# Input load split into four DMAs with a reordered first norm, and the final norm shared between VectorE, GpSimd and ScalarE

A Trainium2 kernel in raw Bass, reviewed for correctness before it was run.

## The reference

~~~python
import jax, jax.numpy as jnp
from jax import lax
import numpy as np
D_MODEL = 1024
BATCH = 1
SEQ = 256
DEPTH = 2
GRID_W = 64
CTX_LEN = 256
N_MIXERS = 3
MOD_CHUNKS = 6
NORM_EPS = 1e-6
SGU_CHUNK = 128
SGU_WIDTH = 2 * D_MODEL
SGU_GROUPS = 8
SGU_GROUP_DIM = SGU_WIDTH // SGU_GROUPS
POOL_WINDOWS = (2, 4, 8, 16)
POOL_WIDTH = D_MODEL
POOL_GROUPS = len(POOL_WINDOWS)
POOL_GROUP_DIM = POOL_WIDTH // POOL_GROUPS
HEAD_DIM = 128
N_Q_HEADS = D_MODEL // HEAD_DIM
N_KV_HEADS = 2
Q_PER_KV = N_Q_HEADS // N_KV_HEADS
AXIS_DIM = HEAD_DIM // 2
ROPE_THETA = 10000.0
ATTN_BLOCK = 128
PEER_HEADS = 8
PEER_KEYS = 128
PEER_EXPERTS = PEER_KEYS * PEER_KEYS
PEER_TOPK = 16
PEER_QDIM = 256
PEER_HALF = PEER_QDIM // 2
PEER_CHUNK = 128
kernel_name = 'hybrid_diffusion_sgu_pool_gqa_peer'
def _rmsnorm(x, gain):
    xf = x.astype(jnp.float32)
    y = xf * lax.rsqrt(jnp.mean(xf * xf, axis=-1, keepdims=True) + NORM_EPS)
    return (y * gain.astype(jnp.float32)).astype(x.dtype)
def _modulate(x, gain, shift, scale):
    return _rmsnorm(x, gain) * (1 + scale) + shift
def _gelu(x):
    return jax.nn.gelu(x, approximate=False)
def _sgu_mixer(h, w_in, v_gain, w_s, b_s, w_out):
    bsz, length, _ = h.shape
    z = _gelu(h @ w_in)
    u, v = z[..., :SGU_WIDTH], z[..., SGU_WIDTH:]
    v = _rmsnorm(v, v_gain).reshape(bsz, length // SGU_CHUNK, SGU_CHUNK, SGU_GROUPS, SGU_GROUP_DIM)
    sv = jnp.einsum('gpq,bnqgd->bnpgd', w_s, v) + b_s.T[:, :, None]
    return (u * sv.reshape(bsz, length, SGU_WIDTH)) @ w_out
def _pool_mixer(h, w_in, w_grp, scale, w_out):
    bsz, length, _ = h.shape
    z = (h @ w_in).astype(jnp.float32).reshape(bsz, length, POOL_GROUPS, POOL_GROUP_DIM)
    cs = jnp.concatenate([jnp.zeros_like(z[:, :1]), jnp.cumsum(z, axis=1)], axis=1)
    t = jnp.arange(length)[:, None]
    half = jnp.array(POOL_WINDOWS, dtype=jnp.int32)[None, :] // 2
    lo = jnp.clip(t - half, 0, length)
    hi = jnp.clip(t + half, 0, length)
    gidx = jnp.arange(POOL_GROUPS)[None, :]
    cnt = (hi - lo).astype(jnp.float32)[None, :, :, None]
    pooled = (cs[:, hi, gidx] - cs[:, lo, gidx]) / cnt - z
    y = jnp.einsum('blgc,gcd->blgd', pooled, w_grp.astype(jnp.float32)).reshape(bsz, length, POOL_WIDTH)
    y = (y * scale.astype(jnp.float32)).astype(h.dtype)
    return y @ w_out
def _axial_rope_tables(length):
    rows = length // GRID_W
    r, col = jnp.meshgrid(jnp.arange(rows), jnp.arange(GRID_W), indexing='ij')
    pos = jnp.stack([r.reshape(-1), col.reshape(-1)], axis=-1).astype(jnp.float32)
    freqs = ROPE_THETA ** (-jnp.arange(0, AXIS_DIM, 2, dtype=jnp.float32) / AXIS_DIM)
    ang = pos[:, :, None] * freqs
    return jnp.cos(ang), jnp.sin(ang)
def _apply_axial_rope(x, cos, sin):
    xf = x.astype(jnp.float32).reshape(*x.shape[:-1], 2, AXIS_DIM)
    x1, x2 = xf[..., :AXIS_DIM // 2], xf[..., AXIS_DIM // 2:]
    c = cos[None, :, None]
    s = sin[None, :, None]
    out = jnp.concatenate([x1 * c - x2 * s, x2 * c + x1 * s], axis=-1)
    return out.reshape(x.shape).astype(x.dtype)
def _attend(q, k, v):
    s = jnp.einsum('bqhgd,bkhd->bhgqk', q, k).astype(jnp.float32) * (HEAD_DIM ** -0.5)
    p = jax.nn.softmax(s, axis=-1).astype(v.dtype)
    return jnp.einsum('bhgqk,bkhd->bqhgd', p, v)
def _attn_mixer(h_lat, h_ctx, w_qkv, q_gain, k_gain, w_o, need_ctx):
    def project(h):
        b, l, _ = h.shape
        qkv = h @ w_qkv
        nq, nk = N_Q_HEADS * HEAD_DIM, N_KV_HEADS * HEAD_DIM
        q = _rmsnorm(qkv[..., :nq].reshape(b, l, N_Q_HEADS, HEAD_DIM), q_gain)
        k = _rmsnorm(qkv[..., nq:nq + nk].reshape(b, l, N_KV_HEADS, HEAD_DIM), k_gain)
        v = qkv[..., nq + nk:].reshape(b, l, N_KV_HEADS, HEAD_DIM)
        return q, k, v
    bsz, length, _ = h_lat.shape
    ctx_len = h_ctx.shape[1]
    q_lat, k_lat, v_lat = project(h_lat)
    q_ctx, k_ctx, v_ctx = project(h_ctx)
    cos, sin = _axial_rope_tables(length)
    q_lat = _apply_axial_rope(q_lat, cos, sin).reshape(bsz, length, N_KV_HEADS, Q_PER_KV, HEAD_DIM)
    k_lat = _apply_axial_rope(k_lat, cos, sin)
    keys = jnp.concatenate([k_lat, k_ctx], axis=1)
    vals = jnp.concatenate([v_lat, v_ctx], axis=1)
    qb = q_lat.reshape(bsz, length // ATTN_BLOCK, ATTN_BLOCK, N_KV_HEADS, Q_PER_KV, HEAD_DIM).swapaxes(0, 1)
    o = lax.map(lambda blk: _attend(blk, keys, vals), qb)
    y_lat = o.swapaxes(0, 1).reshape(bsz, length, N_Q_HEADS * HEAD_DIM) @ w_o
    y_ctx = None
    if need_ctx:
        qc = q_ctx.reshape(bsz, ctx_len, N_KV_HEADS, Q_PER_KV, HEAD_DIM)
        y_ctx = _attend(qc, k_ctx, v_ctx).reshape(bsz, ctx_len, N_Q_HEADS * HEAD_DIM) @ w_o
    return y_lat, y_ctx
def _peer(h, w_q, k1, k2, u_tab, v_tab):
    n_tok = h.shape[0]
    q = (h @ w_q).reshape(n_tok, PEER_HEADS, PEER_QDIM)
    s1 = jnp.einsum('thd,hnd->thn', q[..., :PEER_HALF], k1).astype(jnp.float32)
    s2 = jnp.einsum('thd,hnd->thn', q[..., PEER_HALF:], k2).astype(jnp.float32)
    v1, i1 = lax.top_k(s1, PEER_TOPK)
    v2, i2 = lax.top_k(s2, PEER_TOPK)
    cand = (v1[..., :, None] + v2[..., None, :]).reshape(n_tok, PEER_HEADS, PEER_TOPK * PEER_TOPK)
    cidx = (i1[..., :, None] * PEER_KEYS + i2[..., None, :]).reshape(n_tok, PEER_HEADS, PEER_TOPK * PEER_TOPK)
    best, pos = lax.top_k(cand, PEER_TOPK)
    eidx = jnp.take_along_axis(cidx, pos, axis=-1)
    gate = jax.nn.softmax(best, axis=-1).astype(h.dtype)
    def block(args):
        hc, ic, gc = args
        act = jnp.einsum('chkd,cd->chk', jnp.take(u_tab, ic, axis=0), hc)
        return jnp.einsum('chk,chkd->cd', _gelu(act) * gc, jnp.take(v_tab, ic, axis=0))
    nb = n_tok // PEER_CHUNK
    out = lax.map(block, (h.reshape(nb, PEER_CHUNK, -1),
                          eidx.reshape(nb, PEER_CHUNK, PEER_HEADS, PEER_TOPK),
                          gate.reshape(nb, PEER_CHUNK, PEER_HEADS, PEER_TOPK)))
    return out.reshape(n_tok, -1)
def setup_inputs(seed: int = 0) -> dict:
    key = jax.random.key(seed)
    ks = iter(jax.random.split(key, 32))
    def nrm(shape, scale):
        return jax.random.normal(next(ks), shape, jnp.float32) * scale
    d = D_MODEL
    n_sgu = len(range(0, DEPTH, N_MIXERS))
    n_pool = len(range(1, DEPTH, N_MIXERS))
    n_attn = len(range(2, DEPTH, N_MIXERS))
    qkv_w = (N_Q_HEADS + 2 * N_KV_HEADS) * HEAD_DIM
    return {
        'x': nrm((BATCH, SEQ, d), 1.0),
        'c': nrm((BATCH, d), 1.0),
        'ctx': nrm((BATCH, CTX_LEN, d), 1.0),
        'c_ctx': nrm((d,), 1.0),
        'ada_w': nrm((DEPTH, d, MOD_CHUNKS * d), 0.5 * d ** -0.5),
        'ada_b': nrm((DEPTH, MOD_CHUNKS * d), 0.02),
        'norm1_g': 1.0 + nrm((DEPTH, d), 0.05),
        'norm2_g': 1.0 + nrm((DEPTH, d), 0.05),
        'sgu_w_in': nrm((n_sgu, d, 2 * SGU_WIDTH), d ** -0.5),
        'sgu_v_gain': 1.0 + nrm((n_sgu, SGU_WIDTH), 0.05),
        'sgu_w_s': nrm((n_sgu, SGU_GROUPS, SGU_CHUNK, SGU_CHUNK), SGU_CHUNK ** -0.5),
        'sgu_b_s': 1.0 + nrm((n_sgu, SGU_GROUPS, SGU_CHUNK), 0.05),
        'sgu_w_out': nrm((n_sgu, SGU_WIDTH, d), SGU_WIDTH ** -0.5),
        'pool_w_in': nrm((n_pool, d, POOL_WIDTH), d ** -0.5),
        'pool_w_grp': nrm((n_pool, POOL_GROUPS, POOL_GROUP_DIM, POOL_GROUP_DIM), POOL_GROUP_DIM ** -0.5),
        'pool_scale': 1.0 + nrm((n_pool, POOL_WIDTH), 0.05),
        'pool_w_out': nrm((n_pool, POOL_WIDTH, d), POOL_WIDTH ** -0.5),
        'attn_w_qkv': nrm((n_attn, d, qkv_w), d ** -0.5),
        'attn_q_gain': 1.0 + nrm((n_attn, HEAD_DIM), 0.05),
        'attn_k_gain': 1.0 + nrm((n_attn, HEAD_DIM), 0.05),
        'attn_w_o': nrm((n_attn, N_Q_HEADS * HEAD_DIM, d), (N_Q_HEADS * HEAD_DIM) ** -0.5),
        'peer_w_q': nrm((DEPTH, d, PEER_HEADS * PEER_QDIM), d ** -0.5),
        'peer_k1': nrm((DEPTH, PEER_HEADS, PEER_KEYS, PEER_HALF), PEER_HALF ** -0.5),
        'peer_k2': nrm((DEPTH, PEER_HEADS, PEER_KEYS, PEER_HALF), PEER_HALF ** -0.5),
        'peer_u': nrm((DEPTH, PEER_EXPERTS, d), d ** -0.5),
        'peer_v': nrm((DEPTH, PEER_EXPERTS, d), PEER_HEADS ** -0.5),
        'final_gain': 1.0 + nrm((d,), 0.05),
    }
def reference(x, c, ctx, c_ctx, ada_w, ada_b, norm1_g, norm2_g, sgu_w_in, sgu_v_gain, sgu_w_s, sgu_b_s,
              sgu_w_out, pool_w_in, pool_w_grp, pool_scale, pool_w_out, attn_w_qkv, attn_q_gain, attn_k_gain,
              attn_w_o, peer_w_q, peer_k1, peer_k2, peer_u, peer_v, final_gain):
    bsz, seq, d = x.shape
    ctx_len = ctx.shape[1]
    x_lat, x_ctx = x, ctx
    for i in range(DEPTH):
        kind, j = i % N_MIXERS, i // N_MIXERS
        need_ctx = i < DEPTH - 1
        mod_lat = jnp.split((jax.nn.silu(c) @ ada_w[i] + ada_b[i])[:, None, :], MOD_CHUNKS, axis=-1)
        mod_ctx = jnp.split((jax.nn.silu(c_ctx) @ ada_w[i] + ada_b[i])[None, None, :], MOD_CHUNKS, axis=-1)
        h_lat = _modulate(x_lat, norm1_g[i], mod_lat[0], mod_lat[1])
        h_ctx = _modulate(x_ctx, norm1_g[i], mod_ctx[0], mod_ctx[1]) if (need_ctx or kind == 2) else None
        y_ctx = None
        if kind == 0:
            y_lat = _sgu_mixer(h_lat, sgu_w_in[j], sgu_v_gain[j], sgu_w_s[j], sgu_b_s[j], sgu_w_out[j])
            if need_ctx:
                y_ctx = _sgu_mixer(h_ctx, sgu_w_in[j], sgu_v_gain[j], sgu_w_s[j], sgu_b_s[j], sgu_w_out[j])
        elif kind == 1:
            y_lat = _pool_mixer(h_lat, pool_w_in[j], pool_w_grp[j], pool_scale[j], pool_w_out[j])
            if need_ctx:
                y_ctx = _pool_mixer(h_ctx, pool_w_in[j], pool_w_grp[j], pool_scale[j], pool_w_out[j])
        else:
            y_lat, y_ctx = _attn_mixer(h_lat, h_ctx, attn_w_qkv[j], attn_q_gain[j], attn_k_gain[j],
                                       attn_w_o[j], need_ctx)
        x_lat = x_lat + mod_lat[2] * y_lat
        if need_ctx:
            x_ctx = x_ctx + mod_ctx[2] * y_ctx
        f_lat_in = _modulate(x_lat, norm2_g[i], mod_lat[3], mod_lat[4]).reshape(bsz * seq, d)
        if need_ctx:
            f_ctx_in = _modulate(x_ctx, norm2_g[i], mod_ctx[3], mod_ctx[4]).reshape(bsz * ctx_len, d)
            f = _peer(jnp.concatenate([f_lat_in, f_ctx_in], axis=0), peer_w_q[i], peer_k1[i], peer_k2[i],
                      peer_u[i], peer_v[i])
            f_lat = f[:bsz * seq]
            x_ctx = x_ctx + mod_ctx[5] * f[bsz * seq:].reshape(bsz, ctx_len, d)
        else:
            f_lat = _peer(f_lat_in, peer_w_q[i], peer_k1[i], peer_k2[i], peer_u[i], peer_v[i])
        x_lat = x_lat + mod_lat[5] * f_lat.reshape(bsz, seq, d)
    return _rmsnorm(x_lat, final_gain)
_drawn_inputs = setup_inputs
def setup_inputs(seed=0):
    import zlib
    import numpy as np
    out = dict(_drawn_inputs(seed))
    spreads = {}
    factors = {'norm2_g': 2.966, 'sgu_v_gain': 4.01, 'sgu_b_s': 4.168, 'pool_scale': 4.04}
    for name, (base, spread) in spreads.items():
        noise = np.random.default_rng([zlib.crc32(name.encode()), seed]).standard_normal(out[name].shape)
        drawn = base * np.exp(spread * noise) if base else spread * noise
        out[name] = __import__('jax').numpy.asarray(drawn.astype(out[name].dtype))
    for name, factor in factors.items():
        out[name] = (out[name] * factor).astype(out[name].dtype)
    return out
~~~

## The kernel before

This version passed the check below.

Parts that the change does not touch are left out, as marked.

~~~python
from contextlib import ExitStack
import concourse.bass as bass
import numpy as np
from concourse import mybir
P = 128
D = 1024
KT = D // P
T = 256
TT = T // P
LAYERS = 2
CHUNKS = 6
EPS = 1e-6
SGU_W = 2048
SGU_FT = SGU_W // P
SGU_G = 8
HEADS = 8
KEYS = 128
TOPK = 16
HK = HEADS * TOPK
PG = 4
PAD = 8
EXP_TILES = KEYS
RAW = 4
BANKS = 4
HALF = 512
BAND = KEYS // 2
GRP = 8
NGRP = T // GRP
PAIRS = NGRP // 2
POOL_ORDER = [4, 5, 6, 7, 2, 3, 0, 1]
STREAM = [("w_v", 0, 16), ("w_u", 0, 16), ("w_out", 0, 16), ("w_q", 0, 16), ("u", 0, EXP_TILES), ("v", 0, EXP_TILES),
          ("p_in", 1, 8), ("p_out", 1, 8), ("w_q", 1, 16), ("u", 1, EXP_TILES), ("v", 1, EXP_TILES)]
BASE = {}
TOTAL = 0
# ... lines 35 to 37 left out
def build(nc, xt_d, c_d, ada_d, adab_d, n1_d, n2_d, fg_d, w_in_d, vg_d, ws_d, bs_d, w_out_d, p_in_d, p_grp_d,
# ... lines 39 to 41 left out
    ALU, ACT, AX = mybir.AluOpType, mybir.ActivationFunctionType, mybir.AxisListType
# ... lines 43 to 50 left out
    with ctx:
        def sb(name, shape, dt=fp32, at=None):
            return (at or ctx).enter_context(nc.sbuf_tensor(name, shape, dt))
        def sem(name):
            return ctx.enter_context(nc.semaphore(name))
        XT = sb("XT", [P, KT, T])
# ... lines 57 to 104 left out
        with ExitStack() as mix:
            UV = sb("UV", [P, 32, T], at=mix)
# ... lines 107 to 114 left out
            Z = sb("Z", [P, KT, PAD + T + PAD], at=mix)
# ... lines 116 to 134 left out
        with ExitStack() as tk:
            sb("under_topk", [P, 80 * T], at=tk)
            S = sb("S", [P, TT, 2 * HEADS, KEYS], at=tk)
# ... lines 138 to 141 left out
            C = sb("C", [P, HEADS, TOPK * TOPK], at=tk)
            M = sb("M", [P, HK // 2, TOPK], bf16, at=tk)
# ... lines 144 to 147 left out
            zsum = sb("zsum", [P, TT * HEADS], at=tk)
        with ExitStack() as rr:
            R = sb("R", [P, EXP_TILES, T], at=rr)
        with ExitStack() as oo:
            sb("under_otok", [P, 88 * T], at=oo)
            otok = sb("otok", [P, TT, D], at=oo)
        ring = [ctx.enter_context(nc.psum_tensor(f"ring{b}", [P, 512], fp32)) for b in range(BANKS)]
        O = [ctx.enter_context(nc.psum_tensor(f"O{b}", [P, 512], fp32)) for b in range(2)]
        O23 = ctx.enter_context(nc.psum_tensor("O23", [P, D], fp32))
        O += [O23[:, 0:HALF], O23[:, HALF:]]
        s_first = sem("s_first")
        s_bias = sem("s_bias")
        s_x = sem("s_x")
        s_keys = sem("s_keys")
        s_small = sem("s_small")
        s_const = sem("s_const")
        s_silu = sem("s_silu")
        s_ada = [sem(f"s_ada{x}") for x in range(4)]
        s_gates = [sem(f"s_gates{x}") for x in range(6)]
        s_front = [sem(f"s_front{x}") for x in range(16)]
        s_half = sem("s_half")
        s_hl = sem("s_hl")
        s_sum = sem("s_sum")
        s_query = sem("s_query")
        s_query_sum = sem("s_query_sum")
# ... lines 173 to 185 left out
        s_bank_v = sem("s_bank_v")
        s_res = sem("s_res")
        s_sq = sem("s_sq")
        s_ms = sem("s_ms")
        s_tot = sem("s_tot")
        s_std = sem("s_std")
        s_inv = sem("s_inv")
        s_rstd = sem("s_rstd")
        s_first_l = sem("s_first_l")
        s_unit = sem("s_unit")
        s_fraw = [sem(f"s_fraw{x}") for x in range(9)]
        s_gain = sem("s_gain")
        s_rooted = sem("s_rooted")
        s_xn = sem("s_xn")
        s_hf = sem("s_hf")
        s_hH = sem("s_hH")
        s_hin = sem("s_hin")
        s_vc = sem("s_vc")
        s_ssq = sem("s_ssq")
        s_vstd = sem("s_vstd")
        s_vn = sem("s_vn")
        s_mixed = sem("s_mixed")
        s_sv = sem("s_sv")
        s_gf = sem("s_gf")
        s_gH = sem("s_gH")
        s_gL = sem("s_gL")
        s_sc = sem("s_sc")
        s_scc = sem("s_scc")
# ... lines 214 to 229 left out
        s_vstep = sem("s_vstep")
        s_out = sem("s_out")
        block = ctx.enter_context(nc.Block())
        def pool_bank(n):
# ... lines 234 to 240 left out
        def modcol(layer, chunk, j=0, n=KT):
            at = (layer * CHUNKS + chunk) * KT + j
            return mod[:, at:at + n]
        wsn = sq[:, :, :].rearrange("p a b -> p (a b)").rearrange("p (c n) -> p c n", c=TT)
        MIX_AT = {3: (0, 1), 4: (2, 3), 5: (4, 5), 6: (6, 7), 8: (8, 9), 11: (10, 11), 13: (12, 13), 14: (14, 15)}
        HIGH_AT = {8: (0, 1), 9: (2, 3), 10: (4, 5), 11: (6, 7), 12: (8,), 13: (9, 10), 14: (11,), 15: (12, 13)}
        LOW_AT = {9: (0, 1), 10: (2, 3), 11: (4, 5), 12: (6, 7), 13: (8,), 14: (9, 10), 15: (11,)}
        bias_loads = [(adab[:, :], adab_d), (n1[:, :], n1_d)]
        small_loads = [(n2[:, :], n2_d), (fg[:, :], fg_d), (vg[:, :], vg_d), (ps[:, :], ps_d), (bs[:, :, :], bs_d),
                       (ws[:, :, :], ws_d)]
        BIAS, SMALL = 16 * len(bias_loads), 16 * len(small_loads)
        NORMS = 2 * LAYERS + 1
        ADA_FRONT, ADA_U0, ADA_V0, ADA_U1 = 2 * KT, 5 * KT, 6 * KT, 11 * KT
        ADA_U = (ADA_U0, ADA_U1)
        U_LOADS = (0, 2, 3, 4, 5, 6, 8, 9, 10, 11, 12, 13)
        U_ADA = (0, 1, 2, 4, 5, 6, 7, 8)
        OUT_LOADS = (6, 7, 9, 10, 11, 12)
        def gate_slot(m):
            return (m - ADA_FRONT + 2) % 6
        ADA_END = 12 * KT
        ADA_SLOTS = tuple(s for s in range(12) if s % 3 < 2)
        OUT_ADA = (1, 1, 1, 1, 1, 1, 0, 0, 1, 1, 0, 1, 1, 2, 0, 0)
        BLOCK_GROUPS = 3
        FRONT_RAW = range(3, 12)
        def raw_count(t):
            skipped = sum(x % RAW == t % RAW for x in FRONT_RAW)
            return 16 * (t // RAW + 1) - (16 * skipped if t >= FRONT_RAW.stop else 0)
        BLOCK_TILES = 4 * BLOCK_GROUPS
        V_LO, V_HI = BAND, 124
        W_V, W_U, W_OUT = BASE["w_v", 0], BASE["w_u", 0], BASE["w_out", 0]
        ACT_EVACS = 32
        QUERY_NARROW, QUERY_WIDE = 3, 13
        ACT_PER_LAYER = QUERY_NARROW + EXP_TILES
        SEARCH = BAND
        NARROW = 4
        WIDE_TILES = EXP_TILES - NARROW
        STEP_US = [1.71 + 1.32 * (n == 10) for n in range(23)]
        STEP_US += [2.38 + 1.5 * (n % 4 == 0) for n in range(16)] + [2.34, 2.34, 0.6, 2.9, 2.6] + [1.81, 2.5, 1.22] * 8 + [2.8]
        SUM_US, TILE_US, FIRST_SUM_US = 0.42, 2.84, 13.0
        SUMS_AFTER = {}
# ... lines 281 to 286 left out
        SUMS_REST = range(tile, BAND)
        GATE_UNIT = 2.0 ** 14
        HALVES = (0, BASE["p_in", 1] - BASE["u", 0])
        BY_POOL = (BASE["u", 0], BASE["u", 1] - SEARCH)
        WHOLE = (BASE["u", 0] + SEARCH, BASE["u", 1] + SEARCH - (BASE["p_in", 1] - BASE["u", 0] - SEARCH))
        @block.sync
        def _(sp):
# ... lines 294 to 308 left out
                if t in FRONT_RAW:
                    if t == FRONT_RAW[-1]:
                        sp.wait_ge(s_acc, 1)
                    sp.dma_start(front_raw[t - 3][:, :], stream_dram["w_v", 0][t]).then_inc(s_fraw[t - 3], 16)
                else:
                    if t >= RAW:
                        sp.wait_ge(s_pe, t - RAW + 1)
                    sp.dma_start(raw[t % RAW][:, :], stream_dram["w_v", 0][t]).then_inc(s_raw[t % RAW], 16)
            def load_ada_v(x, k):
                sp.wait_ge(s_acc, KT * x + (ADA_V0 + k - 3))
                sp.dma_start(ada_v[k % 4][:, :], ada_d[ds(KT * x + (ADA_V0 + k), 1)]).then_inc(s_ada[k % 4], 16)
            sp.dma_start(csT[:, :], c_d).then_inc(s_first, 16)
            sp.dma_start(XT[:, :, :], xt_d).then_inc(s_x, 16)
            for g in range(4):
                if g == 0:
                    load_gate(0)
                load_front(4 * g)
                load_front(4 * g + 1)
                load_gate(3 * g + (g == 0))
                load_front(4 * g + 2)
                load_front(4 * g + 3)
                if g:
                    load_gate(3 * g + 1)
                load_gate(3 * g + 2)
            for dst, src in small_loads:
# ... lines 334 to 386 left out
                    with sp.Fori(0, V_LO // 4) as i:
                        for s in range(4):
                            load(src, base, i, s)
                    with sp.Fori(0, (V_HI - V_LO) // 12) as x:
                        for s in range(12):
                            load(src, base, 3 * x + V_LO // 4, s)
                            if s in ADA_SLOTS:
                                load_ada_v(x, ADA_SLOTS.index(s))
                    done = V_HI
                with sp.Fori(done // 4, tiles // 4) as i:
                    for s in range(4):
                        load(src, base, i, s)
            for p in range(4):
                sp.wait_ge(s_hf, p + 1)
                sp.dma_start(out_d[:, 2 * p:2 * p + 2, :], hf[:, 2 * p:2 * p + 2, :]).then_inc(s_out, 16)
            sp.wait_ge(s_out, 64)
        @block.gpsimd
        def _(pool):
            pool.memset(ident[:, :], 0.0).then_inc(s_const, 1)
            pool.memset(mean_w[:, :], 1.0 / D).then_inc(s_const, 1)
            pool.memset(eps[:, :], EPS).then_inc(s_const, 1)
            pool.iota(iota[:, :], [[1, KEYS]], base=0, channel_multiplier=0,
                      allow_small_or_imprecise_dtypes=True).then_inc(s_const, 1)
            pool.wait_ge(s_const, 4)
            pool.affine_select(out=ident[:, :], in_=ident[:, :], compare_op=ALU.not_equal, fill=1.0, base=0,
                               pattern=[[-1, P]], channel_multiplier=1).then_inc(s_const, 1)
            def low_second(base, i, s, n=1, place=None):
                pool.wait_ge(s_h, 4 * i + (base + s + 1))
                nc.gpsimd.tensor_tensor(wL[s % RAW][:, HALF:], (place or raw[s % RAW])[:, HALF:],
                                        wH[s % RAW][:, HALF:].bitcast(fp32), ALU.subtract).then_inc(s_l1, n)
            def low_early(s, n=1):
                pool.wait_ge(s_h, W_OUT + s + 1)
                for at in range(0, D, 2 * P):
                    ins = nc.gpsimd.tensor_tensor(wL[s][:, at:at + 2 * P], raw[s][:, at:at + 2 * P],
                                                  wH[s][:, at:at + 2 * P].bitcast(fp32), ALU.subtract)
                ins.then_inc(s_l1, n)
            def low_out(i, s, n=1):
                pool.wait_ge(s_h, 4 * i + (W_OUT + s + 1))
                nc.gpsimd.tensor_tensor(wL[s][:, :], raw[s][:, :], wH[s][:, :].bitcast(fp32), ALU.subtract).then_inc(s_l1, n)
            def front_low(t):
                pool.wait_ge(s_h, t + 1)
                for at in (0, HALF):
                    src = front_raw[t - 3] if t in FRONT_RAW else raw[t % RAW]
                    nc.gpsimd.tensor_tensor(wL[t % RAW][:, at:at + HALF], src[:, at:at + HALF],
                                            wH[t % RAW][:, at:at + HALF].bitcast(fp32), ALU.subtract).then_inc(s_first_l, 1)
            def low_whole(base, i, s):
                pool.wait_ge(s_h, 4 * i + (base + s + 1))
                nc.gpsimd.tensor_tensor(wL[s % RAW][:, :], raw[s % RAW][:, :], wH[s % RAW][:, :].bitcast(fp32),
                                        ALU.subtract).then_inc(s_low_p, 1)
            for layer in range(LAYERS):
                base, end = (0, BASE["p_in", 1])[layer], BASE["u", layer]
                if layer == 0:
# ... lines 439 to 443 left out
                    low_out(0, 3)
                    with pool.Fori(1, 4) as i:
                        for s in range(4):
                            low_out(i, s)
                else:
                    for s in (2, 3):
                        low_second(base, 0, s)
                    pool.wait_ge(s_l1, BASE["w_q", 1] - HALVES[1])
                for t in range(16):
                    low_second(BASE["w_q", layer], 0, t, place=spare if t == 4 else None)
                with pool.Fori(0, SEARCH // 4) as i:
                    for s in range(4):
                        low_whole(end, i, s)
                if layer == 0:
                    low_second(BASE["p_in", 1], 0, 0)
                    low_second(BASE["p_in", 1], 0, 1)
                    pool.wait_ge(s_h, BASE["p_in", 1] + 3)
                    pool.wait_ge(s_acc, ADA_U1)
                    pool.dma_start(UV[:, 0:8, :], p_grp_d).then_inc(s_late, 16)
                    pool.wait_ge(s_pe, BASE["v", 0] + 116)
                    pool.dma_start(keys[:, 0], k1_d[1]).then_inc(s_late, 16)
                    pool.dma_start(keys[:, 1], k2_d[1]).then_inc(s_late, 16)
        @block.scalar
        def _(act):
            def split_high(base, i, s, place=None):
                act.wait_ge(s_raw[s % RAW], 16 * i + raw_count(base + s))
                nc.scalar.activation(wH[s % RAW][:, :], (place or raw[s % RAW])[:, :], ACT.Copy).then_inc(s_h, 1)
            def ahead(base, i, s):
                split_high(base, i, s + 3)
            def square(j):
                return nc.scalar.activation(sq[:, j, :], XT[:, j, :], ACT.Square).then_inc(s_sq, 1)
            def root(n):
                for tt in range(TT):
                    act.wait_ge(s_ms, TT * n + tt + 1)
                    nc.scalar.activation(std[:, tt:tt + 1], O[tt][:, 0:1], ACT.Sqrt, bias=eps[:, :]).then_inc(s_std, 1)
# ... lines 479 to 482 left out
            def norm(n):
                root(n)
                if n % 2:
                    split_high(BASE["w_q", n // 2], 0, 2)
                if n < NORMS - 1:
                    for k in range(KT):
                        high_h(n, k)
            def gated_high(f, count):
                act.wait_ge(s_gf, count)
                nc.scalar.activation(gH[:, f, :], UV[:, SGU_FT + f, :], ACT.Copy).then_inc(s_gH, 1)
            def warm():
                nc.scalar.activation(tick[:, 6:7], eps[:, :], ACT.Gelu)
            def warm_root():
                nc.scalar.activation(tick[:, 6:7], eps[:, :], ACT.Sqrt)
            for dst, src in bias_loads:
                act.dma_start(dst, src).then_inc(s_bias, 16)
            act.wait_ge(s_first, 16)
            nc.scalar.activation(csT[:, :], csT[:, :], ACT.Silu).then_inc(s_silu, 1)
            act.wait_ge(s_const, 5)
            warm_root()
            act.wait_ge(s_x, 16)
            for j in range(KT):
                square(j)
            split_high(W_V, 0, 0)
            root(0)
            def front_h(k):
                act.wait_ge(s_acc, 2 * k + 1)
                nc.scalar.activation(gs[:, 0, k:k + 1], modcol(0, 1, k, 1), ACT.Identity, scale=n1[:, k:k + 1],
                                     bias=adab[:, KT + k:KT + k + 1]).then_inc(s_gain, 1)
                act.wait_ge(s_rooted, k + 1)
                act.wait_ge(s_gain, 2 * k + 1)
                nc.scalar.activation(sq[:, k, :], sq[:, k, :], ACT.Copy, scale=gs[:, 0, k:k + 1]).then_inc(s_xn, 1)
                act.wait_ge(s_acc, 2 * k + 2)
                nc.scalar.activation(modcol(0, 0, k, 1), modcol(0, 0, k, 1), ACT.Identity,
                                     bias=adab[:, k:k + 1]).then_inc(s_gain, 1)
                act.wait_ge(s_gain, 2 * k + 2)
                high_h(0, k)
            def front_high(t):
                if t in FRONT_RAW:
                    act.wait_ge(s_fraw[t - 3], 16)
                    if t >= RAW:
                        act.wait_ge(s_pe, t - RAW + 1)
                    nc.scalar.activation(wH[t % RAW][:, :], front_raw[t - 3][:, :], ACT.Copy).then_inc(s_h, 1)
                else:
                    split_high(W_V, 0, t)
# ... lines 528 to 536 left out
            for x in range(2):
                nc.scalar.activation(cond[:, x * HALF:x * HALF + HALF], O[2 + x][:, :], ACT.Copy).then_inc(s_cond, 1)
            warm()
            for layer in range(LAYERS):
                if layer == 0:
# ... lines 542 to 563 left out
                    for t in range(16):
# ... lines 565 to 570 left out
                        act.wait_ge(s_pe, W_U + t + 1)
                        nc.scalar.activation(UV[:, t, :], ring[t % 4][:, 0:T], ACT.Gelu).then_inc(s_bank_a, 1)
                        for f in HIGH_AT.get(t, ()):
                            gated_high(f, f + 1)
# ... lines 575 to 579 left out
                    for x in range(2):
                        nc.scalar.activation(O[2 + x][:, :], cond[:, x * HALF:x * HALF + HALF], ACT.Copy).then_inc(s_filled, 1)
                    for j in range(KT):
                        for kk in range(2):
# ... lines 584 to 643 left out
                for t in range(16):
# ... lines 645 to 650 left out
                    if t < QUERY_NARROW:
                        nc.scalar.activation(UV[:, t, :], ring[t % 4][:, 0:T], ACT.Copy).then_inc(s_bank_a, 1)
                    else:
                        nc.scalar.activation(UV[:, t, :], ring[t % 4][:, T:2 * T], ACT.Copy).then_inc(s_query, 1)
                def experts(lo, hi):
                    with act.Fori(lo // 4, hi // 4) as i:
                        for s in range(4):
# ... lines 658 to 661 left out
                def gelu(i, s):
                    row = R[:, ds(4 * i + (BAND + s), 1), :]
                    nc.scalar.activation(row, row, ACT.Gelu).then_inc(s_bank_a, 1)
                def search_experts(lo, hi, first=False):
                    with act.Fori(lo // 4, hi // 4) as i:
                        for s in range(4):
# ... lines 668 to 680 left out
                for t in range(40, 44):
# ... lines 682 to 685 left out
                    act.wait_ge(s_pe, BASE["u", layer] + t + 1)
                    nc.scalar.activation(R[:, t, :], ring[t % 4][:, T:2 * T], ACT.Copy).then_inc(s_hl, 1)
                    if t == 40:
                        act.wait_ge(s_diff, layer + 1)
# ... lines 690 to 694 left out
                for t in (BAND - 3, BAND - 2):
                    nc.scalar.activation(R[:, t, :], R[:, t, :], ACT.Gelu).then_inc(s_bank_a, 1)
                def wide_experts(lo, hi):
                    with act.Fori(lo // 4, hi // 4) as i:
                        for s in range(4):
# ... lines 700 to 711 left out
                def split_gated(i, s, first=False):
                    if not first:
                        act.wait_ge(s_pe, 4 * i + (BASE["v", layer] + s - 3))
                    nc.scalar.activation(gateH[s % 4][:, :], R[:, ds(4 * i + s, 1), :].rearrange("p a t -> p (a t)"),
                                         ACT.Copy).then_inc(s_gH2, 1)
                last = BAND // 4 - 1
                for s in range(4):
# ... lines 719 to 725 left out
                    act.wait_ge(s_pe, BASE["u", layer] + BAND + 4 * last + s + 1)
                    nc.scalar.activation(R[:, BAND + 4 * last + s, :], ring[s][:, T:2 * T], ACT.Copy).then_inc(s_hl, 1)
                act.wait_ge(s_sum, wide_before(layer, EXP_TILES))
                gelu(last, 3)
# ... lines 730 to 748 left out
                ahead_gated(31, 0)
                if layer < LAYERS - 1:
                    for s in (1, 2):
                        ahead(base, 31, s)
                act.wait_ge(s_half, layer + 1)
                for tt in range(TT):
                    nc.scalar.activation(otok[:, tt, 0:512], O[2 * tt][:, :], ACT.Copy).then_inc(s_oc_a, 1)
                act.wait_ge(s_pe, base + EXP_TILES)
                nc.scalar.activation(otok[:, 1, 512:1024], O[3][:, :], ACT.Copy).then_inc(s_oc_a, 1)
                for j in range(KT):
                    act.wait_ge(s_res, KT * layer + j + 1)
                    square(j)
                if layer < LAYERS - 1:
                    ahead(base, 31, 3)
                norm(2 * layer + 2)
        @block.vector
        def _(dve):
            steps = [0]
            def step(ins):
                steps[0] += 1
                ins.then_inc(s_vstep, 1)
                return steps[0]
            def after(n):
                dve.wait_ge(s_vstep, n)
            def low_first(base, i, s, n=1, place=None):
                width = D if base < W_OUT and base + 4 * i + s < W_OUT else HALF
                dve.wait_ge(s_h, 4 * i + (base + s + 1))
                nc.vector.tensor_tensor(wL[s % RAW][:, 0:width], (place or raw[s % RAW])[:, 0:width],
                                        wH[s % RAW][:, 0:width].bitcast(fp32), ALU.subtract).then_inc(s_l0, n)
            def front_low(t):
# ... lines 779 to 805 left out
            def modulations(lo_chunk, hi_chunk, norms, unit=None):
                lo, hi = lo_chunk * KT, hi_chunk * KT
                dve.wait_ge(s_acc, hi)
                last = step(nc.vector.tensor_tensor(mod[:, lo:hi], mod[:, lo:hi], adab[:, lo:hi], ALU.add))
                after(last)
                if unit is not None:
                    last = step(nc.vector.tensor_scalar(mod[:, lo:hi], mod[:, lo:hi], unit, None, ALU.mult))
                for m in norms:
                    gain = (n1, n2)[m % 2]
                    last = step(nc.vector.scalar_tensor_tensor(gs[:, m, :], modcol(m // 2, 3 * (m % 2) + 1), 1.0,
                                                               gain[:, m // 2 * KT:m // 2 * KT + KT], ALU.add, ALU.mult))
                after(last)
            def inverse_root(n):
                dve.wait_ge(s_std, TT * (n + 1))
                nc.vector.reciprocal(inv[:, :], std[:, :]).then_inc(s_inv, 1)
            def scaled(n, k):
                nc.vector.scalar_tensor_tensor(sq[:, k, :], XT[:, k, :], gs[:, n, k:k + 1], O[2][:, 0:T], ALU.mult,
                                               ALU.mult).then_inc(s_xn, 1)
            def low_h(n, k):
                dve.wait_ge(s_hH, KT * n + k + 1)
                nc.vector.scalar_tensor_tensor(hL[:, k, :], sq[:, k, :], modcol(n // 2, 3 * (n % 2), k, 1),
                                               hH[:, k, :].bitcast(fp32), ALU.add, ALU.subtract).then_inc(s_hin, 1)
            def norm(n):
                inverse_root(n)
                dve.wait_ge(s_rstd, n + 1)
                if n == NORMS - 1:
                    for k in range(KT):
                        ins = nc.vector.scalar_tensor_tensor(hf[:, k, :], XT[:, k, :], fg[:, k:k + 1], O[2][:, 0:T], ALU.mult,
                                                             ALU.mult)
                        if k % 2:
                            ins.then_inc(s_hf, 1)
                    return
                scaled(n, 0)
                scaled(n, 1)
                for k in range(KT):
                    low_h(n, k)
                    if k + 2 < KT:
                        scaled(n, k + 2)
                    if k == 3 and n % 2:
                        low_first(BASE["w_q", n // 2], 0, 2)
                    if k == 3 and n == 2:
                        low_first(BASE["p_in", 1], 0, 2)
# ... lines 848 to 858 left out
            def residual(layer, chunk, j, bank, half=0):
                return nc.vector.scalar_tensor_tensor(XT[:, j, :], bank[:, half * T:half * T + T],
                                                      modcol(layer, chunk, j, 1), XT[:, j, :], ALU.mult, ALU.add)
            dve.wait_ge(s_const, 5)
# ... lines 863 to 876 left out
                after(step(nc.vector.tensor_scalar(lo_t, ends(place), -half, 0.0, ALU.add, ALU.max)))
                after(step(nc.vector.tensor_tensor(hi_t, hi_t, lo_t, ALU.subtract)))
                step(nc.vector.reciprocal(ends(window(3 + g)), hi_t))
            nc.vector.memset(tick[:, 1:2], 0.0).then_inc(s_bank_v, 4)
            nc.vector.memset(tick[:, 2:3], 0.0).then_inc(s_bank_a, 4)
            dve.wait_ge(s_bias, BIAS)
            nc.vector.scalar_tensor_tensor(adab[:, KT:2 * KT], adab[:, KT:2 * KT], 1.0, n1[:, 0:KT], ALU.add, ALU.mult)\
                .then_inc(s_unit, 1)
            dve.wait_ge(s_row, 2)
            def rooted(k):
                nc.vector.tensor_tensor(sq[:, k, :], XT[:, k, :], O[1][:, 0:T], ALU.mult).then_inc(s_rooted, 1)
            ada_front(0)
            ada_front(1)
            inverse_root(0)
            dve.wait_ge(s_x, 16)
            dve.wait_ge(s_rstd, 1)
            rooted(0)
            rooted(1)
            ada_front(2)
            low_h(0, 0)
            ada_front(3)
            for k in (2, 3, 4):
                rooted(k)
            low_h(0, 1)
            ada_front(4)
            for k in (5, 6, 7):
                rooted(k)
# ... lines 904 to 917 left out
            for layer in range(LAYERS):
                if layer == 0:
                    def gate_tile(f):
                        dve.wait_ge(s_mixed, f + 1)
                        g = f // (SGU_FT // SGU_G)
                        nc.vector.scalar_tensor_tensor(
                            hf[:, f % 8, :].rearrange("p (c t) -> p c t", c=TT),
                            O[f % 4][:, 0:T].rearrange("p (c t) -> p c t", c=TT), vg[:, f:f + 1],
                            bs[:, g:g + 1, :].to_broadcast([P, TT, P]), ALU.mult, ALU.add).then_inc(s_sv, 1)
                    def gate_by(f):
                        dve.wait_ge(s_sv, f + 1)
# ... lines 929 to 935 left out
                    for t in range(16):
# ... lines 937 to 945 left out
                        if t == 1:
# ... lines 947 to 949 left out
                            for c in range(TT):
                                nc.vector.tensor_scalar(wsn[:, c, :], ws[:, :, :].rearrange("p g t -> p (g t)"),
                                                        ssum[:, c:c + 1], None, ALU.mult).then_inc(s_vn, 1)
                        if t == 10:
                            modulations(2, 3, ())
# ... lines 955 to 982 left out
                else:
                    base = BASE["p_in", 1]
                    W = PAD + T + PAD
# ... lines 986 to 989 left out
                    def pooled_low(n):
                        dve.wait_ge(s_gH, SGU_FT + n + 1)
                        f = POOL_ORDER[n]
                        nc.vector.scalar_tensor_tensor(gL[:, n, :], pool_bank(n)[:, 0:T], ps[:, f:f + 1],
                                                       gH[:, n, :].bitcast(fp32), ALU.mult, ALU.subtract).then_inc(s_gL, 1)
                    def pool(j):
                        g = POOL_ORDER[j] // 2
                        dve.wait_ge(s_bank_v, 4 + KT + j + 1)
# ... lines 998 to 1064 left out
                def query_sum(t):
                    dve.wait_ge(s_query, QUERY_WIDE * layer + t - QUERY_NARROW + 1)
                    nc.vector.tensor_tensor(UV[:, t, :], ring[t % 4][:, 0:T], UV[:, t, :], ALU.add).then_inc(s_query_sum, 1)
                for t in range(16):
                    if t == 2:
# ... lines 1070 to 1152 left out
                def times_gates(i, x, odd, band):
                    dve.wait_ge(s_eq, 2 * i + ((2 * layer + band) * NGRP + x + 1))
                    gates = selG[:, ds(2 * GRP * i + GRP * x, GRP), :, :]
                    nc.vector.tensor_tensor(
                        oneA[2 * odd + x][:, :, :, :].rearrange("p t g (n two) -> p t g n two", two=2),
                        oneE[:, :, None, :].to_broadcast([P, GRP, 2, BAND]).rearrange("p t g (n two) -> p t g n two", two=2),
                        gates[:, :, :, None, :].to_broadcast([P, GRP, 2, BAND // 2, 2]), ALU.mult).then_inc(s_one, 1)
                def multiply(i, x, odd, band):
                    dve.wait_ge(s_grid, 2 * i + ((2 * layer + band) * NGRP + x + 1))
                    r = R[:, band * BAND:(band + 1) * BAND, ds(2 * GRP * i + GRP * x, GRP)]
                    nc.vector.tensor_tensor(r, (O, ring)[band][2 * odd + x][:, :].rearrange("p (t n) -> p n t", t=GRP), r,
                                            ALU.mult).then_inc(s_gated, 1)
                def gate_step(i, odd, s, band, first=False, last=False):
                    if s == 0:
# ... lines 1167 to 1296 left out
                for j in range(KT):
                    if j % 2 == 0:
                        dve.wait_ge(s_ot, layer * 4 + j // 2 + 1)
                    residual(layer, 5, j, ring[j // 2], j % 2).then_inc(s_res, 1)
                norm(2 * layer + 2)
        @block.tensor
        def _(pe):
# ... lines 1304 to 1352 left out
            def gate_block(g, s, kk):
# ... lines 1354 to 1371 left out
                if kk:
                    ins.then_inc(s_pe, 1)
            def stage(name, layer, emptied, before, lo=0, hi=None, **made):
                base = BASE[name, layer]
                tiles = {n: t for n, l, t in STREAM}[name]
# ... lines 1377 to 1380 left out
            def mean(n, j):
# ... lines 1382 to 1386 left out
                for tt in range(TT):
                    ins = mm(O[tt][:, 0:P], sq[:, j, tt * P:tt * P + P], mean_w[:, :], start=(j == first), stop=(j == KT - 1))
                    if j == KT - 1:
                        ins.then_inc(s_ms, 1)
            def spread(n, bank=None):
                pe.wait_ge(s_inv, n + 1)
                for tt in range(TT):
                    ins = mm((O[2] if bank is None else bank)[:, tt * P:tt * P + P], inv[:, tt:tt + 1].to_broadcast([P, P]), ident[:, :],
                             start=True, stop=True)
                ins.then_inc(s_rstd, 1)
            def keep_clock(n, bank=None):
                for _ in range(n):
                    mm((ring[3] if bank is None else bank)[:, 0:P], mean_w[:, :], ident[:, :], start=True, stop=True)
# ... lines 1400 to 1421 left out
            def scores(layer, j):
# ... lines 1423 to 1431 left out
                for tt in range(TT):
                    ins = mm(score_bank(b, tt)[:, j % 4 * P:j % 4 * P + P], UV[:, j, tt * P:tt * P + P],
                             keys[:, j % 2, j // 2, :], start=True, stop=True)
                    if j % 4 == 3:
                        ins.then_inc(s_sc, 1)
            pe.wait_ge(s_const, 5)
            pe.wait_ge(s_silu, 1)
            for k in range(KT):
                ins = mm(O[2 + k // 4][:, k % 4 * P:k % 4 * P + P], csT[:, k:k + 1].to_broadcast([P, P]), ident[:, :],
                         start=True, stop=True)
                if k % 4 == 3:
                    ins.then_inc(s_row, 1)
            keep_clock(6)
            for j in range(KT):
                mean(0, j)
            keep_clock(6)
            spread(0, O[1])
            keep_clock(8, ring[2])
            for layer in range(LAYERS):
                if layer == 0:
                    for s in range(4):
                        gate_block(0, s, 0)
                        if s == 0:
                            gate_block(1, s, 0)
                        gate_block(0, s, 1)
# ... lines 1457 to 1484 left out
                else:
                    def in_tile(j):
                        pe.wait_ge(s_bank_v, KT + j + 1)
                        tile_product(BASE["p_in", 1], j // 4, j % 4, ring[j % 4], hH, hL)
                    def out_blocks(j, lo, hi):
                        for k in range(lo, hi):
                            if k % 4 == 0:
# ... lines 1492 to 1569 left out
                def wide_product(base, i, s, bank, lows, made):
# ... lines 1571 to 1582 left out
                    ins.then_inc(s_pe, 1)
                def search_tiles(lo, hi, first=False):
                    with pe.Fori(lo // 4, hi // 4) as i:
                        for s in range(4):
# ... lines 1587 to 1655 left out
                        pe.wait_ge(s_oc_a, (TT + 1) * (layer + 1))
                        pe.wait_ge(s_oc_v, layer + 1)
                    for tt in range(TT):
                        ins = nc.tensor.transpose(ring[j // 2][:, (j % 2) * T + tt * P:(j % 2) * T + tt * P + P],
                                                  otok[:, tt, j * P:j * P + P], ident[:, :])
                    if j % 2:
                        ins.then_inc(s_ot, 1)
                for j in range(KT):
                    mean(2 * layer + 2, j)
                if layer == 0:
                    keep_clock(4, O[3])
                spread(2 * layer + 2)
                if layer == 0:
                    keep_clock(6, O[3])
def tiles_of(w, n_in):
    n = w.shape[-1]
    w = w.reshape(n_in, KT, P, n // P, P).transpose(3, 0, 2, 1, 4)
    return np.ascontiguousarray(w.reshape(n // P * n_in, P, KT * P))
def kernel(**inputs):
    import concourse.bacc as bacc
    from concourse.bass_utils import run_bass_kernel_spmd
    a = {k: np.asarray(v) for k, v in inputs.items()}
    def cols(w):
        return np.ascontiguousarray(w.reshape(-1, P).T)
    w_gate = a["sgu_w_in"][0][:, SGU_W:].reshape(4, 2, P, 4, HALF).transpose(0, 3, 2, 1, 4)
    w_gate = np.concatenate([w_gate[:, 0:3].reshape(12, P, KT * P), w_gate[:, 3].reshape(4, P, KT * P)])
    arrays = {
        "xt": np.ascontiguousarray(a["x"][0].reshape(T, KT, P).transpose(2, 1, 0)),
        "c": cols(a["c"]),
        "ada": np.ascontiguousarray(a["ada_w"].reshape(LAYERS, D, CHUNKS, KT, P).transpose(0, 2, 3, 4, 1)
                                    .reshape(LAYERS * CHUNKS * KT, P, D)),
        "adab": cols(a["ada_b"]),
        "n1": cols(a["norm1_g"]),
        "n2": cols(a["norm2_g"]),
        "fg": cols(a["final_gain"]),
        "w_in": np.concatenate([tiles_of(a["sgu_w_in"][0][:, :SGU_W], 1), w_gate]),
        "vg": cols(a["sgu_v_gain"]),
# ... lines 1693 to 1709 left out
    args = [nc.dram_tensor(f"in_{k}", v.shape, mybir.dt.from_np(v.dtype), kind="ExternalInput").ap()
            for k, v in arrays.items()]
    out = nc.dram_tensor("out_t", (P, KT, T), mybir.dt.float32, kind="ExternalOutput").ap()
# ... lines 1713 to 1716 left out
~~~

## The change

The change shortens both ends of the kernel. At the start, `XT` arrives in four pieces with a semaphore each, so that squaring can begin on the first pair of tiles. The first root and reciprocal also move earlier, and one clock-keeping burst on TensorE is dropped. At the end, GpSimd takes the last two of eight output tiles: it multiplies by the gain while the statistics are still being computed, then by an SBUF copy of the spread inverse root that ScalarE takes from a second PSUM bank, and ScalarE's queue stores those tiles.

~~~diff
--- before.py
+++ after.py
@@ -156,9 +156,9 @@
         O23 = ctx.enter_context(nc.psum_tensor("O23", [P, D], fp32))
         O += [O23[:, 0:HALF], O23[:, HALF:]]
         s_first = sem("s_first")
         s_bias = sem("s_bias")
-        s_x = sem("s_x")
+        s_x = [sem(f"s_x{x}") for x in range(4)]
         s_keys = sem("s_keys")
         s_small = sem("s_small")
         s_const = sem("s_const")
         s_silu = sem("s_silu")
@@ -197,8 +197,11 @@
         s_gain = sem("s_gain")
         s_rooted = sem("s_rooted")
         s_xn = sem("s_xn")
         s_hf = sem("s_hf")
+        s_hf_p = sem("s_hf_p")
+        s_gained = sem("s_gained")
+        s_spread = sem("s_spread")
         s_hH = sem("s_hH")
         s_hin = sem("s_hin")
         s_vc = sem("s_vc")
         s_ssq = sem("s_ssq")
@@ -249,8 +252,10 @@
         small_loads = [(n2[:, :], n2_d), (fg[:, :], fg_d), (vg[:, :], vg_d), (ps[:, :], ps_d), (bs[:, :, :], bs_d),
                        (ws[:, :, :], ws_d)]
         BIAS, SMALL = 16 * len(bias_loads), 16 * len(small_loads)
         NORMS = 2 * LAYERS + 1
+        BY_DVE = 6
+        gained, spread_out = UV[:, 0:KT - BY_DVE, :], UV[:, KT - BY_DVE, :]
         ADA_FRONT, ADA_U0, ADA_V0, ADA_U1 = 2 * KT, 5 * KT, 6 * KT, 11 * KT
         ADA_U = (ADA_U0, ADA_U1)
         U_LOADS = (0, 2, 3, 4, 5, 6, 8, 9, 10, 11, 12, 13)
         U_ADA = (0, 1, 2, 4, 5, 6, 7, 8)
@@ -317,9 +322,10 @@
             def load_ada_v(x, k):
                 sp.wait_ge(s_acc, KT * x + (ADA_V0 + k - 3))
                 sp.dma_start(ada_v[k % 4][:, :], ada_d[ds(KT * x + (ADA_V0 + k), 1)]).then_inc(s_ada[k % 4], 16)
             sp.dma_start(csT[:, :], c_d).then_inc(s_first, 16)
-            sp.dma_start(XT[:, :, :], xt_d).then_inc(s_x, 16)
+            for x in range(4):
+                sp.dma_start(XT[:, 2 * x:2 * x + 2, :], xt_d[:, 2 * x:2 * x + 2, :]).then_inc(s_x[x], 16)
             for g in range(4):
                 if g == 0:
                     load_gate(0)
                 load_front(4 * g)
@@ -395,12 +401,12 @@
                     done = V_HI
                 with sp.Fori(done // 4, tiles // 4) as i:
                     for s in range(4):
                         load(src, base, i, s)
-            for p in range(4):
+            for p, (lo, hi) in enumerate(((0, 2), (2, 4), (4, BY_DVE))):
                 sp.wait_ge(s_hf, p + 1)
-                sp.dma_start(out_d[:, 2 * p:2 * p + 2, :], hf[:, 2 * p:2 * p + 2, :]).then_inc(s_out, 16)
-            sp.wait_ge(s_out, 64)
+                sp.dma_start(out_d[:, lo:hi, :], hf[:, lo:hi, :]).then_inc(s_out, 16)
+            sp.wait_ge(s_out, 80)
         @block.gpsimd
         def _(pool):
             pool.memset(ident[:, :], 0.0).then_inc(s_const, 1)
             pool.memset(mean_w[:, :], 1.0 / D).then_inc(s_const, 1)
@@ -462,8 +468,16 @@
                     pool.dma_start(UV[:, 0:8, :], p_grp_d).then_inc(s_late, 16)
                     pool.wait_ge(s_pe, BASE["v", 0] + 116)
                     pool.dma_start(keys[:, 0], k1_d[1]).then_inc(s_late, 16)
                     pool.dma_start(keys[:, 1], k2_d[1]).then_inc(s_late, 16)
+            for k in range(BY_DVE, KT):
+                pool.wait_ge(s_res, KT * (LAYERS - 1) + k + 1)
+                nc.gpsimd.tensor_scalar(gained[:, k - BY_DVE, :], XT[:, k, :], fg[:, k:k + 1], None, ALU.mult)\
+                    .then_inc(s_gained, 1)
+            pool.wait_ge(s_gained, KT - BY_DVE)
+            pool.wait_ge(s_spread, 1)
+            for k in range(BY_DVE, KT):
+                nc.gpsimd.tensor_tensor(hf[:, k, :], gained[:, k - BY_DVE, :], spread_out, ALU.mult).then_inc(s_hf_p, 1)
         @block.scalar
         def _(act):
             def split_high(base, i, s, place=None):
                 act.wait_ge(s_raw[s % RAW], 16 * i + raw_count(base + s))
@@ -499,13 +513,14 @@
             act.wait_ge(s_first, 16)
             nc.scalar.activation(csT[:, :], csT[:, :], ACT.Silu).then_inc(s_silu, 1)
             act.wait_ge(s_const, 5)
             warm_root()
-            act.wait_ge(s_x, 16)
             for j in range(KT):
+                if j % 2 == 0:
+                    act.wait_ge(s_x[j // 2], 16)
                 square(j)
+            root(0)
             split_high(W_V, 0, 0)
-            root(0)
             def front_h(k):
                 act.wait_ge(s_acc, 2 * k + 1)
                 nc.scalar.activation(gs[:, 0, k:k + 1], modcol(0, 1, k, 1), ACT.Identity, scale=n1[:, k:k + 1],
                                      bias=adab[:, KT + k:KT + k + 1]).then_inc(s_gain, 1)
@@ -760,8 +775,13 @@
                     square(j)
                 if layer < LAYERS - 1:
                     ahead(base, 31, 3)
                 norm(2 * layer + 2)
+            act.wait_ge(s_rstd, NORMS + 1)
+            nc.scalar.activation(spread_out, O[3][:, 0:T], ACT.Copy).then_inc(s_spread, 1)
+            for lo, hi in ((BY_DVE, BY_DVE + 1), (BY_DVE + 1, KT)):
+                act.wait_ge(s_hf_p, hi - BY_DVE)
+                act.dma_start(out_d[:, lo:hi, :], hf[:, lo:hi, :]).then_inc(s_out, 16)
         @block.vector
         def _(dve):
             steps = [0]
             def step(ins):
@@ -828,12 +848,12 @@
             def norm(n):
                 inverse_root(n)
                 dve.wait_ge(s_rstd, n + 1)
                 if n == NORMS - 1:
-                    for k in range(KT):
+                    for k in range(BY_DVE):
                         ins = nc.vector.scalar_tensor_tensor(hf[:, k, :], XT[:, k, :], fg[:, k:k + 1], O[2][:, 0:T], ALU.mult,
                                                              ALU.mult)
-                        if k % 2:
+                        if k % 2 or k == BY_DVE - 1:
                             ins.then_inc(s_hf, 1)
                     return
                 scaled(n, 0)
                 scaled(n, 1)
@@ -885,11 +905,12 @@
             dve.wait_ge(s_row, 2)
             def rooted(k):
                 nc.vector.tensor_tensor(sq[:, k, :], XT[:, k, :], O[1][:, 0:T], ALU.mult).then_inc(s_rooted, 1)
             ada_front(0)
+            inverse_root(0)
             ada_front(1)
-            inverse_root(0)
-            dve.wait_ge(s_x, 16)
+            for x in range(4):
+                dve.wait_ge(s_x[x], 16)
             dve.wait_ge(s_rstd, 1)
             rooted(0)
             rooted(1)
             ada_front(2)
@@ -1440,9 +1461,8 @@
                 ins = mm(O[2 + k // 4][:, k % 4 * P:k % 4 * P + P], csT[:, k:k + 1].to_broadcast([P, P]), ident[:, :],
                          start=True, stop=True)
                 if k % 4 == 3:
                     ins.then_inc(s_row, 1)
-            keep_clock(6)
             for j in range(KT):
                 mean(0, j)
             keep_clock(6)
             spread(0, O[1])
@@ -1664,9 +1684,11 @@
                     mean(2 * layer + 2, j)
                 if layer == 0:
                     keep_clock(4, O[3])
                 spread(2 * layer + 2)
-                if layer == 0:
+                if layer == LAYERS - 1:
+                    spread(2 * layer + 2, O[3])
+                else:
                     keep_clock(6, O[3])
 def tiles_of(w, n_in):
     n = w.shape[-1]
     w = w.reshape(n_in, KT, P, n // P, P).transpose(3, 0, 2, 1, 4)
~~~

## The check

The check is the build for the chip, then a run in the instruction-level simulator with its race detector on. The run must end, and the outputs must be finite and agree with the reference within bounds. The ways it can end:

A. it passes
B. a data race: two accesses to the same memory (SBUF, PSUM or DRAM) that nothing orders, a PSUM bank conflict among them
C. a semaphore race: a wait that different increments can meet, or an increment or clear that is not ordered with a wait and can change what the wait sees
D. deadlock or hang: instructions wait on each other for ever, whether the build finds the cycle, the simulator stops, or the run times out
E. NaN or inf turns up in an output or on the way
F. wrong values: finite, but they differ from the reference by more than the check allows
G. a read of memory that was never written or still holds another tile's data, or an access out of bounds
H. the build refuses the kernel: no space, an operand or instruction that the hardware rules do not allow, or a check of the builder such as low-precision accumulation
I. the chip stops the program with an error

## The review, before the run

**Aliasing of the new scratch (deserves the least trust).** `gained` is `UV[:, 0:2, :]` and `spread_out` is `UV[:, 2, :]`. `UV` was allocated under `mix`, which has closed. `R` and `otok` reuse that space, so these tiles appear to sit on `R[:, 0:3, :]`.
- GpSimd first writes at `pool.wait_ge(s_res, KT * (LAYERS - 1) + k + 1)`, that is 15 and 16.
- `s_res` reaches 15 only after the DVE residual of layer 1, j = 6, which waits `s_ot` at 8.
- The TensorE transposes behind `s_ot` wait `s_oc_a` and `s_oc_v`, after every v product. All ScalarE, DVE and TensorE uses of `R` therefore come before.
- `otok` starts 88·T above the base, clear of the first 3·T.
- `hf`, `sq` and `XT` are live beside `UV` in the SGU, so they are disjoint from it.
- `spread_out` is written even later, behind `s_rstd`.

**`s_rstd`.** There is one increment per `spread`: norms 0 to 4 give 5, and `spread(2 * layer + 2, O[3])` gives 6. DVE waits `n + 1` = 5 and ScalarE waits `NORMS + 1` = 6. All increments come from TensorE in order, so neither wait can be met by the wrong one. Layer 0 still takes the `keep_clock(6, O[3])` branch.

**PSUM.** `O[3]` was last read by ScalarE's `otok` copy, and the transposes wait `s_oc_a` for it. The two halves of `O23` are separate 2 KiB banks. DVE reading `O[2]` therefore does not collide with TensorE writing `O[3]` or ScalarE reading it. GpSimd touches only SBUF, which the Trainium skill's page "PSUM — Partial Sum Buffer" requires; that is why the ScalarE copy exists.

**GpSimd chain.**
- `s_gained` reaches 2 and the wait is `KT - BY_DVE` = 2, so the second instruction does not rely on program order.
- `s_spread` reaches 1, wait 1.
- `XT[:, 6:8]` has no writer after the residual.
- `fg` came by DMA early. GpSimd does not wait `s_small` itself, but DVE's use of the same small loads orders it through `s_res`.
- The `tensor_scalar` and `tensor_tensor` call forms match ones already used.

**Stores.**
- DVE covers k = 0..5 and increments `s_hf` at k = 1, 3, 5. SP waits 1, 2, 3 for columns 0:2, 2:4, 4:6.
- ScalarE waits `s_hf_p` at 1 and 2 for 6:7 and 7:8. All eight tiles are written and stored once.
- `s_out` receives 3·16 + 2·16 = 80, and SP waits 80. Two queues share it, but 80 is the full sum, so no subset can meet the wait.

**Input split.** Each `s_x[x]` gets exactly 16. ScalarE waits for piece `j // 2` before `square(j)`; DVE waits for all four before `rooted(0)`. No other `s_x` use is shown; a leftover in an omitted line would fail the build.

**Start reordering.**
- `inverse_root(0)` before `ada_front(1)` waits `s_std` = 2. That needs `root(0)`, then the means, then the squares, then the input DMAs. None of these depends on `ada_front(1)`, so there is no cycle.
- `root(0)` before `split_high(W_V, 0, 0)` only delays `s_h`; its consumers still wait on it.
- `ada_front(1)` may now overlap `spread(0, O[1])` and `keep_clock(8, ring[2])`. Its body is omitted. `ada_front(0)` already overlapped the means in `O[0]` and `O[1]`, and `ada_front(2)` overlapped the `ring[2]` burst, so neither bank should be touched.
- The removed `keep_clock(6)` only wrote `ring[3]` and signalled nothing.

**Numerics.** Both paths compute (XT·gain)·rstd in fp32. `O[3]` is made from the same `inv` as `O[2]`.

**Resources.** Six more semaphores and no new SBUF or PSUM. The visible list is under the 256 on the core, of which some are reserved.

Chances: A 91%, B 3%, C 1.5%, D 1%, E 0.5%, F 1%, G 0.5%, H 1%, I 0.5%.

Forecast: A

## The result

The version passed the check. It also gave the right result on a Trainium2 chip.

## Which parts matter

Each of these was run through the same check:

- the change without its part at lines 399 to 466 (from `for p in range(4):`) of the kernel before: deadlocked ("DeadlockException: Deadlock detected! / simulate(): machine quiescent with 5 timeline(s) still parked — deadlock: /   core 0 I-1134: parked on SemWait { wait: SyncWait { sync_type: semaphore, id: 179, ant_name: Some("s_hf"), wait_mode: sem_ge_imm, wait_value: Some(4), wait_reg: None }, receive_overhead_ns: 0 }")

## Why

The result shows that the change holds. One run with a part left out bears on one coupling; the rest is read from the printed lines and, where lines are left out, inferred.

**Store counts.** The final loop on VectorE is `for k in range(BY_DVE):` with `BY_DVE = 6`. It increments `s_hf` under `if k % 2 or k == BY_DVE - 1:`, at k = 1, 3 and 5, so three times. The new SP loop has three trips and waits for 1, 2 and 3.

The run without the part at lines 399 to 466 decides how tight this is. There the old loop `for p in range(4):` comes back, and its last trip waits for 4. VectorE comes to its end after the third increment, and nothing later in its code raises `s_hf`. SP is the waiter, the missing fourth increment has no holder, and the report names `s_hf` with `wait_value: Some(4)`. That span also takes in the GpSimd tail, the only place that raises `s_hf_p`, on which ScalarE waits before its stores. The message counts five parked timelines and details one, so the others are not settled by it.

**Completion.** SP issues three stores and ScalarE two, each adding 16 to `s_out`. `sp.wait_ge(s_out, 80)` asks for the whole sum, so no subset can meet it. Keeping 64 would have let SP finish with a store still in flight (not run).

**The second spread.** `s_rstd` rises once per `spread`: five for the norms, then a sixth for `spread(2 * layer + 2, O[3])`. ScalarE waits `NORMS + 1` = 6 before it copies `O[3]`, while VectorE waits 5 and reads `O[2]`. A ScalarE wait of 5 would have left the copy unordered against the matmul that fills `O[3]` (not run). The two tiles are the 2 KiB halves of `O23`, so the two readers use separate banks.

**Scratch in reused space.** `gained` and `spread_out` are `UV[:, 0:3, :]`, over the first tiles of `R`. GpSimd's first write waits for `s_res` at 15. That is a layer 1 residual, behind `s_ot`. The transposes that raise `s_ot` wait for `s_oc_a` and `s_oc_v`, and the third `s_oc_a` copy of each layer waits for the last v tile through `act.wait_ge(s_pe, base + EXP_TILES)`. `otok` lies past `under_otok`, 88·T further up. Starting the multiplication without that wait could have put it over live expert rows (not run).

**GpSimd chain.** `pool.wait_ge(s_gained, KT - BY_DVE)` waits for both products, and `pool.wait_ge(s_spread, 1)` for the SBUF copy. GpSimd reads no PSUM, and the ScalarE copy is what makes that possible.

**Split input.** Each piece of `XT` has its own semaphore. ScalarE waits for `s_x[j // 2]` before each pair of squares, and VectorE waits for all four before `rooted(0)`. One shared semaphore with rising waits could have been met by parts of several DMAs (not run).

**Earlier reciprocal.** `inverse_root(0)` now stands before `ada_front(1)`. It waits for ScalarE's `root(0)`, which needs the means, the squares and the four input DMAs. SP issues those DMAs ahead of every gate and front load, so nothing printed in that chain waits for a later VectorE instruction.

What is not settled: the body of `ada_front` and the `s_small` waits are left out, so the ordering of `fg` for GpSimd is inferred. No run isolates the input split or the removed `keep_clock(6)`, and nothing printed says whether the version is faster.

## On a chip

The version also gave the right result on a Trainium2 chip, so the main doubt that a simulator pass leaves is answered for that run. It does not show every timing of the five output stores or of the four input DMAs. The order there rests on the code's semaphores, and nothing shown repeats the chip run under other timings.

## The review in hindsight

The forecast was right. The deciding step was the count of stores: "DVE covers k = 0..5 and increments `s_hf` at k = 1, 3, 5. SP waits 1, 2, 3", together with the 80 on `s_out`. The run with the part left out confirms the coupling on `s_hf`, since a wait for 4 hangs; it never reaches the wait on `s_out`.

Two statements were stronger than their support. "The `tensor_scalar` and `tensor_tensor` call forms match ones already used" is shown for `nc.gpsimd.tensor_tensor`, but the printed `tensor_scalar` calls before the change are on `nc.vector`. That the builder takes the GpSimd form with a per-partition scalar was settled by the passing build.

The ordering of `fg` through "DVE's use of the same small loads" relies on a wait in lines that are left out. It is an inference that the pass agrees with.

## What to carry to other kernels

When a producer's share of the tiles shrinks, recount every consumer of its semaphore: a store loop that keeps its old trip count waits for an increment that never comes, as the run with the part left out showed. When one load becomes several DMAs in flight, give each its own semaphore, or wait only for the full sum of all the DMAs that share one. The Trainium skill's page "DMA: Bandwidth & Descriptors" explains that increments from a later DMA can otherwise fill an earlier one's count.
